# A change to a kernel

A Trainium2 kernel in raw Bass. Each change is traced through the code before it is run; then its result is given, and at the end why.

## The inputs

From the reference program:

~~~python
D_MODEL = 2048
BATCH = 1
SEQ = 256
DEPTH = 2
EXPAND = 2
D_INNER = EXPAND * D_MODEL
PLE_DIM = 256
N_MIXERS = 2
POOL_WINDOWS = (2, 4, 8, 16)
N_POOL_GROUPS = len(POOL_WINDOWS)
POOL_GROUP_DIM = D_INNER // N_POOL_GROUPS
LRU_HEADS = 16
LRU_BLOCK = D_INNER // LRU_HEADS
CONV_WIDTH = 4
LRU_C = 8.0
RMS_EPS = 1e-6
N_POOL_LAYERS = (DEPTH + 1) // 2
N_LRU_LAYERS = DEPTH // 2
MLA_HEADS = 8
MLA_NOPE = 128
MLA_ROPE = 64
MLA_QK = MLA_NOPE + MLA_ROPE
MLA_V = 128
MLA_Q_RANK = 512
MLA_KV_RANK = 512
MLA_WIDTH = MLA_HEADS * MLA_V
ROPE_THETA = 10000.0
Q_BLOCK = 128
SGU_GROUPS = 8
SGU_CHUNK = 128
SGU_WIDTH = 1024
SGU_GROUP_DIM = SGU_WIDTH // SGU_GROUPS
GLA_HEADS = 4
GLA_DK = 128
GLA_DV = 256
GLA_GATE_RANK = 16
GLA_TAU = 16.0
GLA_CHUNK = 128
GLA_WIDTH = GLA_HEADS * GLA_DV
N_BRANCH = 3
BRANCH_WIDTH = 1024
EPS = 1e-6
IN_COLS = sum(IN_SIZES)
IN_SPLITS = tuple(int(c) for c in np.cumsum(IN_SIZES)[:-1])
_drawn_inputs = setup_inputs
def setup_inputs(seed=0):
    out = dict(first_inputs(seed))
    for name, value in second_inputs(seed + 1).items():
        if name != "x":
            out[name + "_2"] = value
    return out
def setup_inputs(seed=0):
    import zlib
    import numpy as np
    out = dict(_drawn_inputs(seed))
    spreads = {}
    factors = {'conv_b': 3.203,
     'lru_ba': 8.0,
     'lru_bx': 8.0,
     'g_ple_in': 3.72,
     'norm_g_2': 8.0,
     'mla_cq_norm_2': 8.0,
     'mla_ckv_norm_2': 8.0,
     'mla_w_uq_2': 3.654,
     'mla_q_norm_2': 8.0,
     'mla_k_norm_2': 8.0,
     'sgu_v_norm_2': 8.0,
     'sgu_b_s_2': 8.0,
     'gla_w_a2_2': 5.455,
     'gla_b_a_2': 8.0,
     'gla_o_norm_2': 8.0}
    for name, (base, spread) in spreads.items():
        noise = np.random.default_rng([zlib.crc32(name.encode()), seed]).standard_normal(out[name].shape)
        drawn = base * np.exp(spread * noise) if base else spread * noise
        out[name] = __import__('jax').numpy.asarray(drawn.astype(out[name].dtype))
    for name, factor in factors.items():
        out[name] = (out[name] * factor).astype(out[name].dtype)
    return out
~~~

## The kernel

This version passes the check below. Parts that the changes do not touch are left out, as marked.

~~~python
from contextlib import ExitStack
import numpy as np
import concourse.bass as bass
from concourse import mybir
P = 128
HALF = P // 2
T = 256
D = 2048
DI = 4096
ND = D // P
NI = DI // P
PLE = 256
# ... lines 13 to 27 left out
PAD = 16
TAPS = 4
HEADS = 16
A_HEADS, NOPE, ROPE, RANK = 8, 128, 64, 512
QK = NOPE + ROPE
G_HEADS, G_DK, G_TAU, LEVELS = 4, 128, 16.0, 8
S_GROUPS = 8
# ... lines 35 to 72 left out
class Chain:
    def __init__(self, sem):
        self.sem, self.steps = sem, 0
    def link(self, eng, ins):
        ins.then_inc(self.sem, 1)
        self.steps += 1
        eng.wait_ge(self.sem, self.steps)
# ... lines 80 to 88 left out
def wait(eng, sem, value):
    if value > 0:
        eng.wait_ge(sem, value)
# ... lines 92 to 105 left out
TABLES = [("ident", P), ("masks", (LEVELS - 1) * HALF), ("tri", P), ("neg", P), ("sel", 4), ("rep1", P),
          ("rep2", P), ("rope_rows", 4), ("inv_freq", 1)]
TABLE, _at = {}, 0
for _name, _n in TABLES:
    TABLE[_name] = slice(_at, _at + _n)
    _at += _n
N_TABLES = _at
def build(nc, weights, x_in, p_in, channels, inv_counts, tables, positions, w_a2, w_s, b_s, x_scratch,
          out):
    with ExitStack() as ctx:
        def sb(name, shape, dt=F32, into=ctx):
            return into.enter_context(nc.sbuf_tensor(name, shape, dt))
        def sem(name):
            return ctx.enter_context(nc.semaphore(name))
# ... lines 120 to 138 left out
            taps_in = sb("taps_in", [P, 2, PAD + T], F32, temps)
            p_raw = sb("p_raw", [P, NP_, T], F32, temps)
            lru_a = sb("lru_a", [P, 2, T], F32, temps)
            decay = sb("decay", [P, NI], F32, temps)
            half_b = sb("half_b", [P, 2, NI], F32, temps)
            tiny = sb("tiny", [P, 4, NI], F32, temps)
        tab = sb("tab", [P, N_TABLES])
        acc_kv = sb("acc_kv", [P, T])
        rstd_kv = sb("rstd_kv", [P, T])
        rope_cos, rope_sin = sb("rope_cos", [P, T]), sb("rope_sin", [P, T])
        def place(name, at, shape, dt=F32):
            with ExitStack() as over:
                if at:
                    sb(f"under_{name}", [P, int(at * 256)], F32, over)
                return sb(name, shape, dt, over)[:]
        inner, wide = place("inner", 0, [P, NI, 2 * T], F32R), place("wide", 64, [P, NI, T])
        o_buf, x_buf = wide[:, 0:ND, :], wide[:, ND:NI, :]
        gated = place("gated", 0, [P, ND, T])
        win, inv_count = place("win", 96, [P, 6, PAD + T]), place("inv_count", 103, [P, 4, T])
        lru_act = [place("lru_act0", 96, [P, 4, T]), place("lru_act1", 100, [P, 4, T])]
        y_abc, merged = place("y_abc", 0, [P, 24, 2 * T], F32R), place("merged", 48, [P, ND, 2 * T], F32R)
        sq_sum = place("sq_sum", 40, [P, 4, T])
        latent = place("latent", 32, [P, 8, 2 * T], F32R)
        pos_int = place("pos_int", 96, [P, T], mybir.dt.int32)
        gqk, g_v = place("gqk", 0, [P, 8, T]), place("g_v", 8, [P, 2, 1024])
        g_x, g_e = place("g_x", 16, [P, 4, T]), place("g_e", 20, [P, 4, T])
        g_d = [place("g_d0", 16, [P, 4, T]), place("g_d1", 20, [P, 4, T])]
        b_cum, g_q = place("b_cum", 24, [P, 4, T]), place("g_q", 28, [P, 4, T])
        v_gla, wa2 = place("v_gla", 48, [P, 8, T]), place("wa2", 56, [P, 512])
        g_o, g_a = place("g_o", 96, [P, 8, T]), place("g_a", 104, [P, 3, P])
        g_sq, g_rstd = place("g_sq", 105.5, [P, 2, T]), place("g_rstd", 107.5, [P, T])
        ka = place("ka", 112.5, [P, T])
        s_v = [place("s_v0", 76, [P, 4, T]), place("s_v1", 108.5, [P, 4, T])]
        s_mix, s_vt = place("s_mix", 0, [P, 8, T]), place("s_vt", 8, [P, 2, 1024])
        w_st, b_st = place("w_st", 16, [P, S_GROUPS, P]), place("b_st", 20, [P, S_GROUPS, P])
        s_stat = place("s_stat", 116, [P, 4])
        s_col, s_rstd = s_stat[:, 0:2], s_stat[:, 2:4]
        q_buf, k_buf = place("q_buf", 48, [P, 12, T]), place("k_buf", 60, [P, 8, T])
        v_att, a_v = place("v_att", 68, [P, 8, T]), place("a_v", 96, [P, 2, 1024])
# ... lines 178 to 184 stand in the diff
        stat = place("stat", 115.5, [P, 96])
        rms_cols, rstd_cols, q_scale = stat[:, 0:32], stat[:, 32:64], stat[:, 64:80]
        s_max, s_bias, s_sum, s_inv = (stat[:, a:a + 4].rearrange("p (a b) -> p a b", b=2)
                                       for a in (80, 84, 88, 92))
        banks = ctx.enter_context(nc.psum_tensor("banks", [P, BANKS, 2 * T], F32))
        ms_bank = ctx.enter_context(nc.psum_tensor("ms_bank", [P, 2 * T], F32))
        pm = ctx.enter_context(nc.psum_tensor("pm", [P, 3, 2 * T], F32))
        raw_in = [sem(f"raw_in{s}") for s in range(SLOTS)]
        hi_done, lo_done, pe_mark = sem("hi_done"), sem("lo_done"), sem("pe_mark")
        dve_read, act_read = sem("dve_read"), sem("act_read")
        act_ready, res_ready = sem("act_ready"), sem("res_ready")
        pool_done, tile_split = sem("pool_done"), sem("tile_split")
        chan_in, counts_in, consts_ready, x_loaded, x_saved = (
            sem("chan_in"), sem("counts_in"), sem("consts_ready"), sem("x_loaded"), sem("x_saved"))
        x_first = [sem(f"x_first{b}") for b in range(4)]
        p_loaded, p_hi, p_ready = sem("p_loaded"), sem("p_hi"), sem("p_ready")
        x_updated, x_hi, x_sq, xs_ready = sem("x_updated"), sem("x_hi"), sem("x_sq"), sem("xs_ready")
        ms_ready, root_ready, rstd_ready = (sem("ms_ready"),
                                                      sem("root_ready"), sem("rstd_ready"))
        sq_used, sq_last, sq_summed, scaled = sem("sq_used"), sem("sq_last"), sem("sq_summed"), sem("scaled")
        lru_root, lru_p, lru_at, lru_m, lru_b, lru_y = (
            sem("lru_root"), sem("lru_p"), sem("lru_at"), sem("lru_m"), sem("lru_b"),
            sem("lru_y"))
        decay_e, out_done = sem("decay_e"), sem("out_done")
        tables_in, small_in, pos_ready, rope_arg, rope_done = (
            sem("tables_in"), sem("small_in"), sem("pos_ready"), sem("rope_arg"), sem("rope_done"))
        inner_ready = sem("inner_ready")
        turned, turn_read = sem("turned"), sem("turn_read")
        gla_logit, gla_arg, gla_exp = sem("gla_logit"), sem("gla_arg"), sem("gla_exp")
        gla_scores_read = sem("gla_scores_read")
        gla_diff, gla_decay, gla_q, gla_k, gla_scores, gla_out, gla_sq, gla_normed = (
            sem("gla_diff"), sem("gla_decay"), sem("gla_q"), sem("gla_k"), sem("gla_scores"),
            sem("gla_out"), sem("gla_sq"), sem("gla_normed"))
        att_qsq, att_rsq, att_qms, att_root, att_diag, att_spread, att_krstd, att_read, att_rep, att_roped = (
# ... lines 219 to 226 stand in the diff
            sem("sgu_read"), sem("sgu_in"))
        act_chain = Chain(sem("act_chain"))
        dve_chain, pool_chain = Chain(sem("dve_chain")), Chain(sem("pool_chain"))
        def col(name, m, n=1):
            c = COLUMN[name]
            return chan[:, c + m:c + m + n]
        from_xs = lambda turn, k: xs[:, k, :]
        from_inner = lambda turn, k: inner[:, k, :]
        stages = []
        def stage(name, products, turns, signals, count=None, readers=None):
            s = Stage(name, products, turns, readers or "D" * len(products))
            s.layer = layer
            s.counts = {}
            s.signals, s.count = signals, count or turns * len(products)
            s.n_banks = {"lru": LRU_BANKS, "squared": ALL_BANKS, "plain": ALL_BANKS}.get(name, BANKS)
            s.by_rows = s.fed or name == "squared" and layer == 1
            stages.append(s)
        for layer in range(2):
            if layer == 0:
                stage("window", [Product(ND, from_xs) for _ in range(4)], NI // 4, "p")
                stage("pooled", [Product(8, lambda turn, k: inner[:, turn * 8 + k, :])
                                 for _ in range(8)], NI // 8, "")
                stage("silu", [Product(ND, from_xs) for _ in range(4)], NI // 4, "t q p")
            else:
                stage("conv", [Product(ND, from_xs) for _ in range(4)], NI // 4, "t q p")
                lru = []
                for h in range(4):
                    lru += [Product(2, lambda turn, k, h=h: inner[:, turn * 8 + 2 * h + k, :])
                            for _ in range(4)] + [Product(ND, from_xs) for _ in range(2)]
                stage("lru", lru, HEADS // 4, "t q p", count=NI,
                      readers="AAAADD" * 4)
            stage("squared", [Product(NI, from_inner) for _ in range(4)], ND // 4, "p", readers="AAAA")
            stage("plain", [Product(NP_, lambda turn, k: xs[:, ND - NP_ + k, :]) for _ in range(16)], 1, "",
                  readers="AAAD" * 4)
            stage("gate", [Product(ND, from_xs) for _ in range(4)], ND // 4, "t q p")
            stages[-1].counts = {"t": ND, "q": ND, "p": ND - 1}
        for layer in (2, 3):
            four = lambda: [Product(ND, from_xs) for _ in range(4)]
            stage("gqk", four(), 2, "")
# ... lines 266 to 353 left out
        def evicted_at(s):
            at = []
            for m in range(s.turns * s.width):
                soonest = at[-1] + (2 if s.name != "gate" and m > 4 and m % 2 else 1) if at else 0
                at.append(max(soonest, 2 * (m - 8) + 1))
            return at
        def events(s, i, u):
            if s.name == "gqk":
                return [divmod(m, 4) for m in range(8)] if i == 1 and u == s.units - 1 else []
            if s.fed:
                return [divmod(m, 4) for m, at in enumerate(evicted_at(s)) if at == (i - 2) * s.units + u]
# ... lines 365 to 400 left out
        def _(pe):
# ... lines 402 to 475 left out
            def turn_tiles(c, use, r, source):
                wait(pe, turn_read, (c * 3 + use) * 4 + r - 1)
                for t in range(4):
                    ins = nc.tensor.transpose(pm[:, r % 2, t * P:(t + 1) * P],
                                              source[:, t, (r // 2) * P:(r // 2 + 1) * P],
                                              tab[:, TABLE["ident"]])
# ... lines 482 to 488 left out
            def gla_scored(c, n):
# ... lines 490 to 497 left out
                for t in range(3 if half else 4):
                    m = 1 << (4 * half + t)
                    for chunk in range(2):
                        span = slice(chunk * P, (chunk + 1) * P)
                        second_half = g_q[:, t, span].rearrange("p (n b m) -> p n b m", b=2, m=m)[:, :, 1, :]
                        ins = nc.tensor.matmul(pm[:, half, t * P + chunk * HALF:t * P + (chunk + 1) * HALF],
# ... lines 504 to 523 left out
            def gla(c):
# ... lines 525 to 528 left out
                wait(pe, att_done, c * A_HEADS)
# ... lines 530 to 549 left out
            def spatial_gate(c):
# ... lines 551 to 563 left out
                for g in range(S_GROUPS):
                    q = c * S_GROUPS + g
                    yield 57 + 2 * (g // 2)
                    if g == 0:
                        pe.wait_ge(sgu_w, c + 1)
                        pe.wait_ge(turn_read, c * 12 + 8)
                    if g >= 2:
                        pe.wait_ge(sgu_read, q - 1)
                    for chunk in range(2):
                        ins = nc.tensor.matmul(pm[:, g % 2, chunk * P:(chunk + 1) * P],
                                               s_vt[:, chunk, g * P:(g + 1) * P], w_st[:, g, :],
                                               start=True, stop=True)
                    ins.then_inc(sgu_mix, 1)
            def attention_sums(c, r):
                pe.wait_ge(att_qsq, 4 * c + r + 1)
                half = r % 2
                for tb in range(2):
                    tok = slice(tb * P, (tb + 1) * P)
                    at = tb * 8 + half * 4 if r < 2 else 16 + half * 8 + tb * 4
                    rope_sq, rows = ((q_sq[:, 4 + half, tok], tab[:, TABLE["sel"]]) if r < 2 else
                                     (kr_sq[:, tok], tab[:, TABLE["rope_rows"]]))
                    nc.tensor.matmul(pm[:, 2, at:at + 4], rope_sq, rows, start=(r == tb == 0),
                                     stop=False, skip_group_check=True)
                    for h in range(4):
                        ins = nc.tensor.matmul(pm[:, 2, at + h:at + h + 1], q_sq[:, h, tok],
                                               ones_col, start=False,
                                               stop=(r == 3 and tb == 1 and h == 3),
                                               skip_group_check=True)
                ins.then_inc(att_qms, 1)
            def attention_spread(c, r):
                pe.wait_ge(att_diag, 2 * c + r + 1)
                if r == 0:
                    pe.wait_ge(turn_read, c * 12 + 12)
                else:
                    pe.wait_ge(att_krstd, 4 * c + 2)
                for b in range(8):
                    at = (b % 2) * T + (b // 4) * P
                    ins = nc.tensor.matmul(pm[:, (b % 4) // 2, at:at + P], mean_d[:, :], diag[:, b, :],
                                           start=True, stop=True)
# ... lines 603 to 621 stand in the diff
                pe.wait_ge(att_probs, g + 1)
                wait(pe, att_pt, g)
                for t in range(3):
                    ins = nc.tensor.transpose(pm[:, 1, t * P:(t + 1) * P],
                                              probs[h % 2][:, t * P:(t + 1) * P],
                                              tab[:, TABLE["ident"]])
                ins.then_inc(att_turned, 1)
            def attention_output(c, h):
                g = c * A_HEADS + h
                pe.wait_ge(att_pt, g + 1)
                wait(pe, att_done, g)
                v0, v1 = (a_v[:, b, h * P:(h + 1) * P] for b in range(2))
                nc.tensor.matmul(pm[:, 2, 0:P], v0, probs_t[:, 0:P], start=True, stop=True)
                nc.tensor.matmul(pm[:, 2, P:T], v0, probs_t[:, P:2 * P], start=True, stop=False)
                nc.tensor.matmul(pm[:, 2, P:T], v1, probs_t[:, 2 * P:3 * P], start=False, stop=True)\
                    .then_inc(att_o, 1)
            def attention(c):
                for r in range(4):
                    yield 59 + 2 * r
                    if r == 0:
                        pe.wait_ge(att_rsq, c + 1)
                        pe.wait_ge(gla_normed, (c + 1) * G_HEADS)
                    attention_sums(c, r)
                yield 66
                pe.wait_ge(sgu_read, (c + 1) * S_GROUPS)
                nc.tensor.matmul(pm[:, 0, 0:T], tab[:, TABLE["rep1"]], ka, start=True, stop=True)
                nc.tensor.matmul(pm[:, 0, T:2 * T], tab[:, TABLE["rep2"]], ka, start=True, stop=True)\
                    .then_inc(att_rep, 1)
                for r in range(4):
                    yield 69 + r
                    if r == 0:
                        pe.wait_ge(att_roped, c + 1)
                        pe.wait_ge(*read_end(named[c + 2, "ukv"]))
                    turn_tiles(c, 2, r, v_att[:, (r % 2) * 4:(r % 2) * 4 + 4, :])
                for r in range(2):
                    yield 74 + 2 * r
                    attention_spread(c, r)
                for h in range(A_HEADS + 2):
                    yield 79 + 3 * h
                    if h < A_HEADS:
# ... lines 662 to 664 left out
                    if 1 <= h <= A_HEADS:
# ... lines 666 to 670 left out
            for n, s in enumerate(stages):
                l = s.layer
                ready = after = None
                if s.fed:
                    if l == 3:
                        pe.wait_ge(att_done, A_HEADS)
# ... lines 677 to 718 left out
        def _(sc):
# ... lines 720 to 788 left out
            def rope_tables():
                sc.wait_ge(rope_arg, 1)
                nc.scalar.activation(rope_sin[:], sq[:], ACT.Sin).then_inc(rope_done, 1)
                nc.scalar.activation(rope_cos[:], acc_kv[:], ACT.Sin).then_inc(rope_done, 1)
# ... lines 793 to 809 left out
                nc.scalar.activation(d, d, ACT.Exp, scale=-1.0).then_inc(gla_decay, 1)
            def gla(c):
                yield -14
                sc.wait_ge(gla_arg, c + 1)
                act_chain.link(sc, nc.scalar.activation(g_e, g_x, ACT.Abs))
                yield -13
                act_chain.link(sc, nc.scalar.activation(g_e, g_e, ACT.Exp, scale=-1.0))
                yield -12
                nc.scalar.activation(g_e, g_e, ACT.Ln, bias=ones_col).then_inc(gla_exp, 1)
                for n in range(2 * G_HEADS):
                    yield scored_at(n) - 4
                    gla_decays(c, n)
            def gla_results(c):
                for r in range(4):
                    yield 1 + r
                    read_turned(c, 0, r, g_v)
                for h in range(G_HEADS):
                    yield scored_at(2 * h + 2) - 1
                    sc.wait_ge(gla_out, c * G_HEADS + h + 1)
                    nc.scalar.activation(g_sq.rearrange("p a b -> p (a b)"), pm[:, 2, :],
                                         ACT.Square).then_inc(gla_sq, 1)
                    yield max(scored_at(2 * h + 2) + 1, 21)
                    root(c + 2, f"gla{h}", 2 * P, eps128_col)
            def spatial_gate(c):
                yield 49
                sc.wait_ge(gla_scores, (c + 1) * 2 * G_HEADS)
                sc.dma_start(w_st[:], w_s[c]).then_inc(sgu_in, 16)
                sc.dma_start(b_st[:], b_s[c]).then_inc(sgu_in, 16)
                for r in range(4):
                    yield 53 + r
                    if r == 0:
                        sc.wait_ge(sgu_rstd, c + 1)
                    read_turned(c, 1, r, s_vt, s_rstd)
            def attention(c):
                for r in range(4):
                    yield 58 + 2 * r
                    if r == 0:
                        sc.wait_ge(*read_end(named[c + 2, "ukv"]))
                    wait(sc, att_qms, 4 * c + r)
# ... lines 849 to 854 stand in the diff
                for r in range(4):
                    yield 70 + r
                    read_turned(c, 2, r, a_v)
                for r in range(2):
                    yield 75 + 2 * r
                    sc.wait_ge(att_spread, 2 * c + r + 1)
                    for b in range(2):
                        at = 4 * r + 2 * b
                        nc.scalar.activation(k_rstd[:, at:at + 2, :].rearrange("p a b -> p (a b)"),
                                             pm[:, b, :], ACT.Copy, scale=float(D)).then_inc(att_krstd, 1)
                for h in range(A_HEADS + 2):
                    g = c * A_HEADS + h
                    if h >= 2:
                        yield 80 + 3 * h
                        sc.wait_ge(att_o, g - 1)
                        nc.scalar.activation(q_buf[:, h - 2, :], pm[:, 2, 0:T], ACT.Copy).then_inc(att_done, 1)
                    yield 81 + 3 * h
                    if 1 <= h <= A_HEADS:
                        sc.wait_ge(att_turned, g)
                        nc.scalar.activation(probs_t[:], pm[:, 1, 0:3 * P], ACT.Copy).then_inc(att_pt, 1)
                    if h < A_HEADS:
                        sc.wait_ge(att_max, g + 1)
                        for tb in range(2):
                            span = slice(0, P) if tb == 0 else slice(P, 3 * P)
                            nc.scalar.activation(probs[h % 2][:, span], att_s[h % 2][:, span], ACT.Exp,
                                                 scale=q_scale[:, tb * 8 + h:tb * 8 + h + 1],
                                                 bias=s_bias[:, h % 2, tb:tb + 1],
                                                 accum_out=s_sum[:, h % 2, tb:tb + 1])\
                                .then_inc(att_exp, 1)
            for b in range(4):
                sc.dma_start(x_buf[:, 4 * b:4 * b + 4, :], x_in[:, 4 * b:4 * b + 4, :]).then_inc(x_first[b], 16)
            sc.dma_start(inv_count[:], inv_counts).then_inc(counts_in, 16)
            split_hi(0, 0, 0)
            sc.wait_ge(chan_in, 16)
            feeds = gelus = 0
            side = None
            for n, s in enumerate(stages):
                l = s.layer
                if s.fed:
# ... lines 894 to 904 left out
                if s.name == "gqk" and l == 2:
                    sc.dma_start(tab[:], tables).then_inc(tables_in, 16)
# ... lines 907 to 1058 left out
        def _(ve):
# ... lines 1060 to 1074 left out
            def update(f, chunk):
                k0, k1 = CHUNKS[chunk]
                o_ = o_buf[:, k0:k1, :]
                if f in (2, 4):
                    ve.wait_ge(scaled, (f // 2 - 1) * ND + k1)
                link(nc.vector.tensor_tensor(o_, o_, rstd_r[:, None, :].broadcast_to([P, k1 - k0, T]), ALU.mult))
                nc.vector.tensor_tensor(x_buf[:, k0:k1, :], x_buf[:, k0:k1, :], o_, ALU.add)\
# ... lines 1082 to 1139 left out
            def rope_angles():
# ... lines 1141 to 1144 left out
                link(nc.vector.tensor_scalar(ang, n_, tab[:, TABLE["inv_freq"]], None, ALU.mult))
# ... lines 1146 to 1173 left out
            def gla_select(c, n):
# ... lines 1175 to 1179 left out
                for t in range(3 if half else 4):
                    level = 4 * half + t
                    m = 1 << level
                    mask = tab[:, TABLE["masks"]][:, level * HALF:(level + 1) * HALF]
                    ins = nc.vector.copy_predicated(
                        g_a[:, 0:2, :].rearrange("p c (n b m) -> p c n b m", b=2, m=m)[:, :, :, 1, :],
                        bits(mask.rearrange("p (n m) -> p n m", m=m))[:, None, :, :]
                        .broadcast_to([P, 2, HALF // m, m]),
# ... lines 1188 to 1190 left out
                if half:
                    nc.vector.tensor_copy(g_a[:, 2, :], pm[:, 1, 3 * P:4 * P])
                    ins = nc.vector.copy_predicated(
                        g_a[:, 0:2, :], bits(tab[:, TABLE["ident"]])[:, None, :].broadcast_to([P, 2, P]),
# ... lines 1195 to 1242 left out
            def spatial_gate(c):
# ... lines 1244 to 1249 left out
                nc.vector.tensor_tensor(w_st[:], w_st[:], tab[:, None, TABLE["tri"]].broadcast_to(
                    [P, S_GROUPS, P]), ALU.mult).then_inc(sgu_w, 1)
                for g in range(S_GROUPS):
                    yield 58 + 2 * (g // 2)
                    ve.wait_ge(sgu_mix, c * S_GROUPS + g + 1)
                    nc.vector.scalar_tensor_tensor(
# ... lines 1256 to 1258 left out
                        op0=ALU.mult, op1=ALU.add).then_inc(sgu_read, 1)
            def rotate(x1, x2, t1, t2, cos, sin):
                nc.vector.tensor_tensor(t1, x1, sin, ALU.mult)
                link(nc.vector.tensor_tensor(t2, x2, sin, ALU.mult))
                link(nc.vector.tensor_tensor(x1, x1, cos, ALU.mult))
                nc.vector.tensor_tensor(x1, x1, t2, ALU.subtract)
                link(nc.vector.tensor_tensor(x2, x2, cos, ALU.mult))
                return nc.vector.tensor_tensor(x2, x2, t1, ALU.add)
            def softmax_start(c, h):
                g, s_, slot = c * A_HEADS + h, att_s[h % 2], h % 2
                neg = tab[:, TABLE["neg"]]
                ve.wait_ge(att_scores, g + 1)
                nc.vector.tensor_tensor(s_[:, 0:P], pm[:, 0, 0:P], k_rstd[:, h, 0:P], ALU.mult)
                nc.vector.tensor_tensor(s_[:, P:3 * P], pm[:, 0, P:3 * P], k_rstd[:, h, :],
                                        ALU.mult).then_inc(att_read, 1)
                ve.wait_ge(att_read, g + 1)
                blocks = s_.rearrange("p (b k) -> p b k", k=P)[:, 0:3:2, :]
                link(nc.vector.tensor_tensor(blocks, blocks, neg[:, None, :].broadcast_to([P, 2, P]),
                                             ALU.add))
                nc.vector.tensor_reduce(s_max[:, slot, 0:1], s_[:, 0:P], mybir.AxisListType.X,
                                        ALU.max)
                link(nc.vector.tensor_reduce(s_max[:, slot, 1:2], s_[:, P:3 * P],
                                             mybir.AxisListType.X, ALU.max))
                for tb in range(2):
                    ins = nc.vector.scalar_tensor_tensor(
                        out=s_bias[:, slot, tb:tb + 1], in0=s_max[:, slot, tb:tb + 1], scalar=-1.0,
                        in1=q_scale[:, tb * 8 + h:tb * 8 + h + 1], op0=ALU.mult, op1=ALU.mult)
                ins.then_inc(att_max, 1)
            def softmax_end(c, h):
                g, p_, slot = c * A_HEADS + h, probs[h % 2], h % 2
                ve.wait_ge(att_exp, 2 * g + 2)
                link(nc.vector.reciprocal(s_inv[:, slot, :], s_sum[:, slot, :]))
                nc.vector.tensor_scalar(p_[:, 0:P], p_[:, 0:P], s_inv[:, slot, 0:1], None, ALU.mult)
                nc.vector.tensor_scalar(p_[:, P:3 * P], p_[:, P:3 * P], s_inv[:, slot, 1:2], None,
                                        ALU.mult).then_inc(att_probs, 1)
            def attention(c):
                x1, x2 = q_buf[:, 8:12:2, :], q_buf[:, 9:12:2, :]
                yield 56
                ve.wait_ge(*read_end(named[c + 2, "ukv"]))
                ve.wait_ge(turned, c * 12 + 8)
                nc.vector.tensor_tensor(kr_sq[:], ka[:], ka[:], ALU.mult)
                nc.vector.tensor_tensor(r1[:], x1, x1, ALU.mult)
                yield 57
                link(nc.vector.tensor_tensor(r2[:], x2, x2, ALU.mult))
                nc.vector.tensor_tensor(q_sq[:, 4:6, :], r1[:], r2[:], ALU.add).then_inc(att_rsq, 1)
                ve.wait_ge(att_rsq, c + 1)
                yield 64
                ve.wait_ge(att_qms, 4 * c + 2)
                nc.vector.tensor_scalar(q_buf[:, 0:8, :], q_buf[:, 0:8, :], col(f"gq_nope{c}", 0),
                                        col(f"gk_nope{c}", 0), ALU.mult, ALU.mult)
                yield 65
                nc.vector.tensor_scalar(x1, x1, col(f"gq_r1{c}", 0), None, ALU.mult)
                link(nc.vector.tensor_scalar(x2, x2, col(f"gq_r2{c}", 0), None, ALU.mult))
# ... lines 1312 to 1325 stand in the diff
                        ve.wait_ge(att_root, c + 1)
                        link(nc.vector.reciprocal(rstd_cols, rms_cols))
                        link(nc.vector.tensor_scalar(q_scale, rstd_cols[:, 0:16], QK ** -0.5, None, ALU.mult))
                    else:
                        ve.wait_ge(att_spread, 2 * c + 1)
                    nc.vector.tensor_tensor(
                        diag[:], tab[:, None, TABLE["ident"]].broadcast_to([P, 8, P]),
                        rstd_cols[:, 16 + 8 * r:24 + 8 * r, None].broadcast_to([P, 8, P]),
                        ALU.mult).then_inc(att_diag, 1)
                for h in range(A_HEADS + 1):
                    if h:
                        yield 79 + 3 * h
                        softmax_end(c, h - 1)
                    if h < A_HEADS:
                        yield 80 + 3 * h
                        if h == 0:
                            ve.wait_ge(att_krstd, 4 * (c + 1))
                        softmax_start(c, h)
            nc.vector.memset(mean_d[:], 1.0 / D)
            nc.vector.memset(power[:, 0:1], -0.5)
            nc.vector.memset(power[:, 1:2], 4 * EPS)
            nc.vector.memset(power[:, 2:3], 1.0)
            nc.vector.memset(power[:, 3:4], EPS)
            nc.vector.memset(power[:, 4:5], G_DK * EPS)
            nc.vector.memset(taps_in[:], 0.0)
            nc.vector.memset(acc[:], 0.0)
            nc.vector.memset(win[:], 0.0).then_inc(consts_ready, 1)
            split_lo(0, 0)
            ve.wait_ge(chan_in, 16)
            def lru_decay():
                nc.vector.tensor_scalar(half_b[:, 0, :], col("lru_ba", 0, NI), 0.5, None, ALU.mult)
                nc.vector.tensor_scalar(half_b[:, 1, :], col("lru_bx", 0, NI), 0.5, None, ALU.mult)
                ve.wait_ge(decay_e, 2)
                e, s2, s_, t_ = (tiny[:, j, :] for j in range(4))
                link(nc.vector.tensor_scalar(t_, e, 2.0, None, ALU.add))
                link(nc.vector.reciprocal(t_, t_))
                link(nc.vector.tensor_tensor(s_, e, t_, ALU.mult))
                yield
                link(nc.vector.tensor_tensor(s2, s_, s_, ALU.mult))
# ... lines 1365 to 1387 left out
            for n, s in enumerate(stages):
# ... lines 1389 to 1400 left out
                def first(i, j):
# ... lines 1402 to 1421 left out
                    elif s.name in ("rope_k", "gqk", "gv", "uq", "ukv"):
                        source = product(s, i, j)
                        dest = {"rope_k": ka, "gqk": gqk, "gv": v_gla, "uq": q_buf, "ukv": k_buf}[s.name]
# ... lines 1425 to 1457 left out
                def second(i, j):
# ... lines 1459 to 1462 left out
                    elif s.name == "conv":
                        x_, o_ = taps_in[:, j % 2, :], wide[:, m, :]
                        ve.wait_ge(act_ready, m + (s.base["t"] + 1))
                        for tap in range(TAPS - 1):
                            at = PAD - (TAPS - 1) + tap
                            ins = nc.vector.scalar_tensor_tensor(
                                out=o_, in0=x_[:, at:at + T], scalar=col(f"conv_w{tap}", m), in1=o_,
# ... lines 1470 to 1480 left out
                    elif s.name in ("silu", "za", "zc", "zb"):
                        y = {"silu": wide, "za": q_buf, "zc": g_o, "zb": s_mix}[s.name]
# ... lines 1483 to 1487 left out
                        if s.name == "za":
                            ve.wait_ge(att_done, (l - 2) * A_HEADS + m + 1)
# ... lines 1490 to 1499 left out
                def gelu(m):
                    v, a = val[:, m % 4, :], act[:, m % 4, :]
                    ve.wait_ge(act_ready, m + (s.base["t"] + 1))
                    if s.name == "ub":
                        ve.wait_ge(sgu_read, (l - 2) * S_GROUPS + m + 1)
# ... lines 1505 to 1615 left out
                            for c in ((0, 1, 2), (3,), (4,))[i - 1]:
                                lows(5, "norm_g1", c)
                        if side is not None:
                            side.run(at_unit(s, i, u))
                window_rest, half_done = half_done, []
                for i in range(s.turns):
                    turn(i)
                while half_done and s.name != "window":
                    second(*divmod(half_done.pop(0), s.width))
                if s.name in ("vb", "ub"):
                    gelu(6)
                    gelu(7)
                    gelus += 1
                if s.name == "mix":
                    assert side.finished()
                    side = None
        @block.gpsimd
        def _(gp):
            link = lambda ins: pool_chain.link(gp, ins)
            def split(dest, source):
                link(nc.gpsimd.tensor_copy(dest[:, 0:T], source))
                nc.gpsimd.tensor_tensor(dest[:, T:2 * T], source, dest[:, 0:T].bitcast(F32),
                                        ALU.subtract).then_inc(pool_done, 1)
            def gla(c):
                for n in range(2 * G_HEADS):
                    yield scored_at(n) - 3
                    gp.wait_ge(gla_decay, c * 2 * G_HEADS + n + 1)
                    h, half = divmod(n, 2)
                    for t in range(4):
                        m = 1 << (4 * half + t)
                        key, decay_ = (a.rearrange("p (n b m) -> p n b m", b=2, m=m)[:, :, 0, :]
                                       for a in (gqk[:, 4 + h, :], g_d[n % 2][:, t, :]))
                        if t == 0:
                            gp.wait_ge(gla_q, c * 2 * G_HEADS + n + 1)
                        ins = nc.gpsimd.tensor_tensor(decay_, decay_, key, ALU.mult)
                    ins.then_inc(gla_k, 1)
            def spatial_gate(c):
                yield 51
                gp.wait_ge(sgu_var, c + 1)
# ... lines 1655 to 1669 stand in the diff
                    ins = nc.gpsimd.tensor_tensor(sq_sum, sq_sum, (act if b % 2 else val)[:, :, :], ALU.add)
                    if b < 3:
                        ins.then_inc(sq_used, 1)
                        gp.wait_ge(sq_used, f * 2 + b)
                link(ins)
                nc.gpsimd.tensor_tensor(sq_sum[:, 0:2, :], sq_sum[:, 0:2, :], sq_sum[:, 2:4, :], ALU.add)\
                    .then_inc(sq_summed, 1)
            gp.wait_ge(consts_ready, 1)
            gp.wait_ge(counts_in, 16)
            side = None
            feeds = 0
            for n, s in enumerate(stages):
                l = s.layer
                if s.fed:
                    if feeds < 5:
                        sum_squares(feeds)
                    feeds += 1
                if s.name == "gv":
                    side = Side(gla(l - 2), spatial_gate(l - 2), attention(l - 2))
                if s.name == "latent":
                    if l == 2:
                        gp.wait_ge(rope_done, 2)
                    link(nc.gpsimd.memset(acc_kv[:], 0.0))
                if s.name in ("squared", "gate", "latent", "vb"):
                    before_ = {"squared": "out", "gate": "gate", "latent": "cq"}
                    if s.name == "vb":
                        gp.wait_ge(ms_ready, norms[l, "cq"] + 1)
                    else:
                        wait(gp, ms_ready, norms[l, before_[s.name]])
                    wait(gp, sgu_ms, l - 2)
                    link(nc.gpsimd.memset(acc[:], 0.0))
                def post(i, j, group=None):
                    m = i * (4 if s.name == "mix" else s.width) + j
                    wait(gp, pool_done, m + s.base["p"])
                    if s.name == "window":
                        x_ = win[:, j % 4, :]
                        gp.wait_ge(*read_of(s, i, j))
                        wait(gp, tile_split, m - 3)
                        src = x_
# ... lines 1709 to 1718 left out
                    elif s.name in ("silu", "za", "zc", "zb"):
                        gp.wait_ge(res_ready, m + (s.base["q"] + 1))
# ... lines 1721 to 1723 left out
                    elif s.name == "mix":
                        gp.wait_ge(res_ready, m + (s.base["q"] + 1))
                        split(merged[:, m, :], act[:, 2 + j % 2, :])
                    elif s.name == "latent":
                        gp.wait_ge(*read_of(s, i, j))
# ... lines 1729 to 1731 left out
                        gp.wait_ge(pool_done, m + (s.base["p"] + 1))
                    elif s.name == "conv":
                        gp.wait_ge(res_ready, m + (s.base["q"] + 1))
                        split(inner[:, m, :], wide[:, m, :])
                    elif s.name == "squared":
                        gp.wait_ge(*read_of(s, i, j))
                        nc.gpsimd.tensor_tensor(acc[:], acc[:], val[:, j, :], ALU.add).then_inc(pool_done, 1)
                        gp.wait_ge(pool_done, m + (s.base["p"] + 1))
                    elif s.name == "gate" and m < ND - 1:
                        gp.wait_ge(res_ready, m + (s.base["q"] + 1))
# ... lines 1742 to 1744 left out
                        gp.wait_ge(pool_done, m + (s.base["p"] + 1))
                def turn(i):
                    if s.name == "lru":
                        for h in range(4):
# ... lines 1749 to 1751 left out
                            gp.wait_ge(*read_of(s, i, 6 * h + 3))
# ... lines 1753 to 1756 left out
                            gp.wait_ge(lru_root, t + 1)
                            nc.gpsimd.tensor_tensor(b_, b_, gate_, ALU.mult).then_inc(lru_b, 1)
                            for j in range(2):
                                z = m + j
                                wait(gp, pool_done, z + s.base["p"])
                                gp.wait_ge(res_ready, z + (s.base["q"] + 1))
# ... lines 1763 to 1779 left out
                def gelu_inner(m):
                    v, a = val[:, m % 4, :], act[:, m % 4, :]
                    gp.wait_ge(*read_of(s, m // 4, m % 4))
                    wait(gp, res_ready, m + (s.base["q"] - 3))
# ... lines 1784 to 1786 left out
                def square_v(m):
                    gp.wait_ge(res_ready, m + (s.base["q"] + 1))
                    wait(gp, pool_done, m + s.base["p"])
# ... lines 1790 to 1810 left out
                if s.name == "wo" and l == 2:
                    gp.wait_ge(x_sq, 5 * 4 + 2)
                    nc.gpsimd.tensor_tensor(sq_sum, val[:, :, :], act[:, :, :], ALU.add).then_inc(sq_used, 2)
                    for b, block_ in ((2, val), (3, act)):
                        gp.wait_ge(x_sq, 5 * 4 + b + 1)
                        gp.wait_ge(sq_used, 5 * 2 + b)
# ... lines 1817 to 1828 left out
def constant_tables():
# ... lines 1830 to 1839 left out
    t["sel"] = (i[:, None] // 32) == np.arange(4)[None]
# ... lines 1841 to 1847 left out
def kernel(**inputs):
# ... lines 1849 to 1868 left out
    names = ("cq", "ckv", "kr", "za", "ub", "vb", "zb", "gq", "gk", "gv", "ar", "zc", "gate")
    part = {n: slice(starts[i], starts[i + 1]) for i, n in enumerate(names)}
    for l in range(2):
        w = a["w_in_2"][l]
        kr_ar = np.concatenate([w[:, part["kr"]], w[:, part["ar"]], np.zeros((D, 48), np.float32)], 1)
        parts += first_by_rows(tiles(np.concatenate([w[:, part["gq"]], w[:, part["gk"]]], 1)))
        parts += [tiles(kr_ar)] + [tiles(w[:, part[n]]) for n in ("gv", "cq", "ckv", "vb")]
        w_q = a["mla_w_uq_2"][l].reshape(RANK, A_HEADS, QK)
        half = ROPE // 2
        parts.append(tiles(np.concatenate(
            [w_q[:, :, :NOPE].reshape(RANK, -1)]
            + [w_q[:, g:g + 4, at:at + half].reshape(RANK, -1)
               for g in (0, 4) for at in (NOPE, NOPE + half)], 1)))
        w_kv = a["mla_w_ukv_2"][l].reshape(RANK, A_HEADS, 2 * P)
# ... lines 1883 to 1915 left out
    arrays = {
# ... lines 1917 to 1924 left out
        "b_s": np.ascontiguousarray(np.broadcast_to(a["sgu_b_s_2"][:, None], (2, P, S_GROUPS, P))),
# ... lines 1926 to 1939 left out
~~~

## The check

Each version is built for the chip and then run in the instruction-level simulator with its race detector on. The run must end, and the outputs must be finite and agree with the reference within bounds. A version can fail by a data race, a semaphore race, a deadlock, NaN or inf, wrong values, a read of memory that it has not written, or a refusal by the build. The simulator fills memory that was never written with NaN and refuses most reads of bytes that still belong to an earlier tile. The race detector takes semaphore waits and drains, with what follows from them, as order. Queue order serves between TensorE's matmuls and transposes, except in the row-tile case below; on another engine it does not order a compute instruction's write after an earlier compute instruction's read, whatever the distance. It also counts as data races, when nothing orders them, two engines on one PSUM bank and 32-partition quadrant, reads included; two matmuls from different row tiles of one tiling mode into one bank and quadrant; and two Pool instructions in which different Q7 cores both read or both write the same 16 partitions, the cores being counted from each operand's start partition. A wait on an engine's compute instruction covers its earlier compute instructions. Most reads of SBUF or PSUM bytes last written under another tensor's name are refused, padding included.

## Change 1, to the kernel above

~~~diff
--- before.py
+++ after.py
@@ -178,7 +178,7 @@
         k_rstd, kr = place("k_rstd", 104, [P, 8, T]), place("kr", 113.5, [P, 2, T])
         q_sq, kr_sq, diag = place("q_sq", 24, [P, 6, T]), place("kr_sq", 30, [P, T]), place("diag", 16, [P, 8, P])
         r1, r2 = place("r1", 76, [P, 2, T]), place("r2", 78, [P, 2, T])
-        qm = [place("qm0", 76, [P, 2, T]), place("qm1", 78, [P, 2, T])]
+        q_rope = place("q_rope", 8, [P, A_HEADS, T])
         probs = [place("probs0", 68, [P, 384]), place("probs1", 69.5, [P, 384])]
         att_s = [place("att_s0", 71, [P, 384]), place("att_s1", 72.5, [P, 384])]
         probs_t = place("probs_t", 74, [P, 384])
@@ -219,8 +219,8 @@
             sem("att_qsq"), sem("att_rsq"), sem("att_qms"), sem("att_root"), sem("att_diag"),
             sem("att_spread"), sem("att_krstd"), sem("att_read"),
             sem("att_rep"), sem("att_roped"))
-        att_qm, att_scores, att_max, att_exp, att_probs, att_turned, att_pt, att_o, att_done = (
-            sem("att_qm"), sem("att_scores"), sem("att_max"), sem("att_exp"),
+        q_turned, q_cleared, q_moved, att_scores, att_max, att_exp, att_probs, att_turned, att_pt, att_o, att_done = (
+            sem("q_turned"), sem("q_cleared"), sem("q_moved"), sem("att_scores"), sem("att_max"), sem("att_exp"),
             sem("att_probs"), sem("att_turned"), sem("att_pt"), sem("att_o"), sem("att_done"))
         sgu_ms, sgu_var, sgu_rstd, sgu_w, sgu_mix, sgu_read, sgu_in = (
             sem("sgu_ms"), sem("sgu_var"), sem("sgu_rstd"), sem("sgu_w"), sem("sgu_mix"),
@@ -603,19 +603,18 @@
                 ins.then_inc(att_spread, 1)
             def attention_scores(c, h):
                 g = c * A_HEADS + h
-                pe.wait_ge(att_qm, g + 1)
                 if h == 0:
+                    pe.wait_ge(q_cleared, c + 1)
+                    pe.wait_ge(q_moved, 128 * (c + 1))
                     pe.wait_ge(att_krstd, 4 * (c + 1))
                 else:
                     pe.wait_ge(att_read, g)
-                q_rope = qm[h % 2]
                 for tb in range(2):
                     keys = slice(0, (tb + 1) * P)
                     o_ = pm[:, 0, 0:P] if tb == 0 else pm[:, 0, P:3 * P]
                     tok = slice(tb * P, (tb + 1) * P)
                     nc.tensor.matmul(o_, q_buf[:, h, tok], k_buf[:, h, keys], start=True, stop=False)
-                    nc.tensor.matmul(o_, q_rope[:, 0, tok], kr[:, 0, keys], start=False, stop=False)
-                    ins = nc.tensor.matmul(o_, q_rope[:, 1, tok], kr[:, 1, keys], start=False, stop=True)
+                    ins = nc.tensor.matmul(o_, q_rope[:, h, tok], kr[:, 0, keys], start=False, stop=True)
                 ins.then_inc(att_scores, 1)
             def attention_turn(c, h):
                 g = c * A_HEADS + h
@@ -849,6 +848,12 @@
                     source = (q_buf if r < 2 else k_buf)[:, 4 * (r % 2):4 * (r % 2) + 4, :]
                     nc.scalar.activation(q_sq[:, 0:4, :], source, ACT.Square).then_inc(att_qsq, 1)
                 yield 67
+                sc.wait_ge(q_turned, c + 1)
+                sc.wait_ge(q_cleared, c + 1)
+                for hh in range(4):
+                    for r in range(2):
+                        sc.dma_start(q_rope[32 * r:32 * r + 32, hh:A_HEADS:4, :],
+                                     q_buf[32 * hh:32 * hh + 32, 8 + r:12:2, :]).then_inc(q_moved, 16)
                 sc.wait_ge(att_qms, 4 * c + 4)
                 nc.scalar.activation(rms_cols, pm[:, 2, 0:32], ACT.Sqrt, scale=1.0 / QK, bias=eps_col)\
                     .then_inc(att_root, 1)
@@ -1312,14 +1317,15 @@
                 cos2, sin2 = (t[:, None, :].broadcast_to([P, 2, T]) for t in (rope_cos[:], rope_sin[:]))
                 yield 66
                 ve.wait_ge(rope_done, 2)
-                link(rotate(x1, x2, r1[:], r2[:], cos2, sin2))
+                rotate(x1, x2, r1[:], r2[:], cos2, sin2).then_inc(q_turned, 1)
+                ve.wait_ge(q_turned, c + 1)
                 yield 67
                 ve.wait_ge(att_rep, c + 1)
                 nc.vector.tensor_scalar(kr[:, 0, :], pm[:, 0, 0:T], col(f"gk_r1{c}", 0), None, ALU.mult)
                 link(nc.vector.tensor_scalar(kr[:, 1, :], pm[:, 0, T:2 * T], col(f"gk_r2{c}", 0), None,
                                              ALU.mult))
-                rotate(kr[:, 0, :], kr[:, 1, :], r1[:, 0, :], r2[:, 0, :], rope_cos[:], rope_sin[:])\
-                    .then_inc(att_roped, 1)
+                link(rotate(kr[:, 0, :], kr[:, 1, :], r1[:, 0, :], r2[:, 0, :], rope_cos[:], rope_sin[:]))
+                nc.vector.tensor_copy(kr[32:64, 0, :], kr[32:64, 1, :]).then_inc(att_roped, 1)
                 for r in range(2):
                     yield (68, 75)[r]
                     if r == 0:
@@ -1655,15 +1661,9 @@
                 nc.gpsimd.tensor_tensor(s_rstd, s_col, power[:, 0:1].broadcast_to([P, 2]), ALU.pow)\
                     .then_inc(sgu_rstd, 1)
             def attention(c):
-                for h in range(A_HEADS):
-                    g, grp = c * A_HEADS + h, h // 4
-                    yield 77 + 3 * h
-                    gp.wait_ge(att_roped, c + 1)
-                    if h >= 2:
-                        gp.wait_ge(att_scores, g - 1)
-                    at = TABLE["sel"].start + h % 4
-                    nc.gpsimd.tensor_scalar(qm[h % 2], q_buf[:, 8 + 2 * grp:10 + 2 * grp, :],
-                                            tab[:, at:at + 1], None, ALU.mult).then_inc(att_qm, 1)
+                yield 66
+                gp.wait_ge(sgu_read, (c + 1) * S_GROUPS)
+                nc.gpsimd.memset(q_rope, 0.0).then_inc(q_cleared, 1)
             def sum_squares(f):
                 for b in range(1, 4):
                     gp.wait_ge(x_sq, f * 4 + b + 1)
~~~

### Trace

1. The diff, in order.
 - Buffers: `qm0`, `qm1` (units 76 to 80) go; `q_rope` comes at unit 8, `[P, 8, T]`.
 - Semaphores: `att_qm` goes; `q_turned`, `q_cleared`, `q_moved` come.
 - PE `attention_scores`: waits on `q_cleared` and `q_moved`; two matmuls per token block instead of three, into the same `pm[:, 0]`.
 - ACT unit 67: two waits and eight DMAs from `q_buf` tiles 8 to 11 into `q_rope`.
 - DVE units 66 and 67: the query rotation signals `q_turned`; a copy `kr[32:64, 1]` to `kr[32:64, 0]` now carries `att_roped`.
 - Pool: eight masked multiplies become one memset of `q_rope` at unit 66.

2. Where does `q_rope` lie? `place` puts `at*256` fp32 below it, so one unit is 1 KiB. It covers 8 KiB, units 8 to 16. Sharing those bytes: `s_vt` (8 to 16), `g_v` (8 to 16), and `inner`, `gated` and `y_abc` from 0. Neighbours are `s_mix` (0 to 8) and `w_st`/`diag` (16 to 20). The top lies far below other placed tensors, so no space is added.

3. Is `s_vt` dead when the memset runs? Pool executes `gp.wait_ge(sgu_read, (c + 1) * S_GROUPS)`. For c=0 the value is 8. DVE raises it once per group after `ve.wait_ge(sgu_mix, ...)`, and `sgu_mix` sits on the last matmul of the group, which reads `s_vt`. ACT's writes of `s_vt` come before those matmuls through `turn_read`. For c=1 the value is 16 and the same path holds. The `g_v` use is older than `s_vt`. The memset is therefore ordered after all printed users.

4. Does each byte of `q_rope` get written under that name before PE reads it? The memset covers 128 partitions by 2048 floats. The DMAs follow `sc.wait_ge(q_cleared, c + 1)`, and PE waits for `q_moved` too. Rows 64 to 127 hold zeros from the memset, under the right name. No NaN fill is left.

5. Layout of the moved data. The weight concatenation gives, for g=0 then 4, first half then second half, four heads of 32 columns. So tile 8 is heads 0-3 first half, 9 second half, 10 heads 4-7 first, 11 second.
 - hh=0, r=0: source partitions 0:32, tiles 8 and 10; destination rows 0:32, heads 0 and 4. Correct.
 - hh=2, r=1: partitions 64:96, tiles 9 and 11; destination rows 32:64, heads 2 and 6. Correct.
 - hh=3, r=1: partitions 96:128, tiles 9, 11; heads 3 and 7. Correct.
 Both sides are `[32, 2, 256]` fp32, so no cast on the ACT queue, and partitions appear only in dim 0, as the Trainium skill's DMA page requires.

6. Key side. The old form masked each head's 32 rows by `sel` and used `kr[:, 0]` and `kr[:, 1]` at all four blocks, so `kr` holds the 32-row halves repeated. After the copy, `kr[:, 0]` rows 0:32 are the first half and rows 32:64 the second. Rows 64:128 are finite and meet zeros. The sum over 128 rows is q1·k1 + q2·k2, equal to the former pair of matmuls. `start=True` stays on the nope matmul and `stop=True` moves to the only rope matmul. The values agree.

7. The copy on DVE. `link(rotate(kr...))` waits on the last add, which covers the earlier subtract into `kr[:, 0]`. The copy then reads `kr[32:64, 1]` and writes `kr[32:64, 0]`, both starting at partition 32, in SBUF. It has one tensor input, so it cannot be the first of the hanging pair on the Vector page; the rotations' two inputs both start at partition 0. `att_roped` comes after it, and PE waits for `att_roped` at unit 69, well before scores at 79.

8. Is the query rotation complete before the DMAs read? `rotate` ends with the add into x2, whose completion raises `q_turned`. The subtract into x1 is earlier on DVE and covered. DVE itself executes `ve.wait_ge(q_turned, c + 1)` before the key rotation reuses `r1` and `r2`, which replaces the link. The chain's count is kept in Python, so losing one link does not shift others.

9. Could `q_moved` be met early? Eight DMAs at 16 make 128; PE waits for 128, then 256. Only the full total satisfies the wait while eight are in flight, so the skill's warning on shared DMA semaphores, partial counts passing for one transfer, does not bite. The c=1 DMAs need `q_turned` at 2, far behind PE's first wait. `q_cleared` and `q_turned` have one incrementing engine each.

10. Does anything overwrite `q_buf` 8 to 11 while the DMAs read? Attention output writes `q_buf[:, h - 2, :]`, tiles 0 to 7. Layer 3's `uq` follows PE's `pe.wait_ge(att_done, A_HEADS)`, and PE has waited for `q_moved`. Pool's `merged` writes (units 48 to 80) follow DVE's results, which follow `att_done`. Ordered.

11. Does anything overwrite `q_rope` before the last scores? `y_abc` tile m takes units 2m to 2m+2, so tiles 4 to 7 lie on it. DVE's `za` result waits `att_done ≥ m + 1`: if `za` goes to tiles 0 to 7, m=4 hits heads 0 and 1 after five heads, and m=7 hits heads 6 and 7 after eight. The destination lines (1721-1723) are left out. `zb` reads `s_mix` at units 0 to 8, which is consistent with `za` using the low tiles later.

12. What did Pool's removed waits cover? `att_roped` and `att_scores` for `qm` alone in the printed lines. Later Pool splits wait `res_ready` from DVE, and DVE waits `att_krstd` at unit 80 and `att_scores` per head, earlier than Pool's former wait at 83. Nothing printed loses its order.

13. A cycle? ACT at 67 now waits on Pool 66 and DVE 66; Pool 66 waits on DVE 64. DVE at 68 waits `att_root` from ACT 67. One way to a cycle would be Pool's unit 66 depending on DVE work behind unit 68, for example through a `res_ready` post. How posts interleave with side units on Pool is left out. Among the printed attention steps: PE groups at 57 to 63, DVE reads at 58 to 64, Pool 66, ACT 67, DVE 68, PE 69, all forward. No cycle is shown, though the margin of one unit is small.

14. Weighing. Values, counts and ordering close. The riskiest new access is `q_rope` over the `s_vt` bytes, closed by `gp.wait_ge(sgu_read, (c + 1) * S_GROUPS)` at the front and `att_done` at the back. The remaining doubts are a deadlock through the new ACT wait on Pool and, below it, a race with an unseen `y_abc` write. The forecast is a pass.

Verdict before the run: it passes the check (chance of passing: 72 in 100).

### Result

The version passed the check. It also gave the right result on a Trainium2 chip.

## Why change 1 passed

A near version failed with a data race:

~~~text
RaceCondition: Serialization hazard (Pool instruction with Q7 core 4 writing SBUF partitions 64-79 then Pool instruction with Q7 core 0 writing SBUF partitions 64-79): the earlier instruction is Pool instruction #619 and engine Pool is only synchronized with Pool instructions through #618 when the current instruction issues; two Q7 cores both reading, or both writing, the same 16 SBUF partitions at the same time can corrupt data and hang the Pool engine (seen on trn2 hardware). Make the Pool engine wait for the earlier instruction's completion before it issues the current one.
Earlier instruction:
[cut]
~~~

From that version to this one:

~~~diff
--- before.py
+++ after.py
@@ -1664,5 +1664,5 @@
                 yield 66
                 gp.wait_ge(sgu_read, (c + 1) * S_GROUPS)
-                nc.gpsimd.memset(q_rope[HALF:P, :, :], 0.0).then_inc(q_cleared, 1)
+                nc.gpsimd.memset(q_rope, 0.0).then_inc(q_cleared, 1)
             def sum_squares(f):
                 for b in range(1, 4):
~~~

The easiest place to break is the new Pool clear of `q_rope`. In the near version `nc.gpsimd.memset(q_rope[HALF:P, :, :], 0.0)` starts at partition 64. Counted from that start, Q7 core 0 writes partitions 64-79. The message has core 4 write those partitions in Pool instruction #619 and core 0 write them in a later one, with Pool synchronized only through #618. The later instruction is this memset: it is the only line that differs, its start puts core 0 on 64-79, and the version with that line changed passes. The cut message does not name it, and which source line #619 is cannot be told.

`gp.wait_ge(sgu_read, (c + 1) * S_GROUPS)` stands before the memset in both versions, so it orders DVE's reads but evidently did not cover #619. In this version `nc.gpsimd.memset(q_rope, 0.0)` covers all 128 partitions from 0. Core 4 then writes 64-79 in both instructions, so no second core meets those partitions; no added wait was needed. The rule is stated by the check and the message, and the message calls the hazard real on trn2.

The whole clear costs no correctness: the DMAs wait for `q_cleared` and then rewrite rows 0 to 63, and rows 64 to 127 stay zero.

The trace in hindsight. The forecast was right, but its reasons cover only part of the risk. Steps 3 and 4 settle the old users of the bytes and the first writes of `q_rope`. No step asks which Q7 cores the memset uses beside the Pool instructions before it, and that is where the near version failed. Step 14 names the `s_vt` bytes as the riskiest access, closed by the `sgu_read` wait; the near version had that wait and still raced. Step 11 rested on left-out destination lines and step 13 on the unseen interleaving of Pool posts. The pass settles both doubts, the race with `y_abc` and the deadlock through ACT's wait on Pool, for this program in the simulator; the chip run also gave the right result.

To carry over. When a change adds a Pool write on part of the partitions, count the Q7 cores from the operand's start partition and compare them with Pool instructions not yet waited for. A wait on another engine's semaphore need not cover the Pool instruction just before.
